# A change to a kernel

A Trainium2 kernel in raw Bass. Each change is traced through the code before it is run; then its result is given, and at the end why.

## The inputs

From the reference program:

~~~python
D_MODEL = 1024
BATCH = 1
SEQ = 256
DEPTH = 2
HEAD_DIM = 64
MLA_HEADS = 6
MLA_NOPE = 64
MLA_ROPE = 32
MLA_V = 64
MLA_QK = MLA_NOPE + MLA_ROPE
Q_LORA = 256
KV_LORA = 128
SWA_HEADS = 6
SWA_KV_HEADS = 2
SWA_GROUP = SWA_HEADS // SWA_KV_HEADS
WINDOW = 128
SB_HEADS = 4
BLOCK = 128
NUM_BUCKETS = 32
MAX_DISTANCE = 128
D_FF = 2816
ROPE_THETA = 10000.0
EPS = 1e-6
MLA_WIDTH = MLA_HEADS * MLA_V
SWA_WIDTH = SWA_HEADS * HEAD_DIM
SB_WIDTH = SB_HEADS * HEAD_DIM
D_MIX = MLA_WIDTH + SWA_WIDTH + SB_WIDTH
IN_SIZES = (Q_LORA, KV_LORA, MLA_ROPE,
            SWA_HEADS * HEAD_DIM, SWA_KV_HEADS * HEAD_DIM, SWA_KV_HEADS * HEAD_DIM,
            3 * SB_HEADS * HEAD_DIM)
D_IN = Q_LORA + KV_LORA + MLA_ROPE + (SWA_HEADS + 2 * SWA_KV_HEADS) * HEAD_DIM + 3 * SB_HEADS * HEAD_DIM
RET_HEADS = D_MODEL // 128
RET_QK_DIM = 64
RET_V_DIM = 128
RET_QK = RET_HEADS * RET_QK_DIM
RET_V = RET_HEADS * RET_V_DIM
CHUNK = 128
ROPE_BASE = 10000.0
POOL_WINDOWS = (2, 4, 8, 16)
def setup_inputs(seed=0):
    out = dict(first_inputs(seed))
    for name, value in second_inputs(seed + 1).items():
        if name != "x":
            out[name + "_2"] = value
    return out
def setup_inputs(seed=0):
    import zlib
    import numpy as np
    out = dict(_drawn_inputs(seed))
    spreads = {}
    factors = {'q_a_norm': 4.73,
     'mla_q_norm': 5.117,
     'mla_k_norm': 5.285,
     'swa_q_norm': 4.613,
     'swa_k_norm': 5.065,
     'sinks': 8.0,
     'b_ada_2': 4.198,
     'norm1_2': 8.0,
     'pool_scale_2': 3.045,
     'norm2_2': 7.736,
     'final_norm_2': 2.843}
    for name, (base, spread) in spreads.items():
        noise = np.random.default_rng([zlib.crc32(name.encode()), seed]).standard_normal(out[name].shape)
        drawn = base * np.exp(spread * noise) if base else spread * noise
        out[name] = __import__('jax').numpy.asarray(drawn.astype(out[name].dtype))
    for name, factor in factors.items():
        out[name] = (out[name] * factor).astype(out[name].dtype)
    return out
~~~

## The kernel

This version passes the check below. Parts that the changes do not touch are left out, as marked.

~~~python
from contextlib import ExitStack
import math
import numpy as np
import concourse.bass as bass
from concourse import mybir
F32 = mybir.dt.float32
F32R = mybir.dt.float32r
I32 = mybir.dt.int32
BF16 = mybir.dt.bfloat16
ALU = mybir.AluOpType
ACT = mybir.ActivationFunctionType
AX = mybir.AxisListType.X
# ... lines 13 to 17 left out
DFF = 2816
# ... lines 19 to 37 left out
STRIPS = DFF // 256
UNITS_FFN = 4 * STRIPS + 2 * STRIPS
# ... lines 40 to 55 left out
    to = [min(len(units), max(4 * e, len(units) * e // 10)) for e in (b - 1, b)]
# ... lines 57 to 73 left out
A_T = 0
# ... lines 75 to 128 left out
        g = np.log1p(-(2.0 ** (-5.0 - h)))
        d = q - row
        c2[:, C2_DECAY + 256 * h:C2_DECAY + 256 * (h + 1)] = np.where(d >= 0, np.exp(g * np.maximum(d, 0)), 0.0) * RQK ** -0.5
    for n, w in enumerate(POOLW):
        t = np.arange(SEQ)
        m = ((t[:, None] <= t[None, :]) & (t[None, :] - t[:, None] < w)) / np.minimum(t + 1.0, w)[None, :] - np.eye(SEQ)
        c2[:, C2_POOL + 384 * n:C2_POOL + 384 * n + 256] = m[0:P, :]
        c2[:, C2_POOL + 384 * n + 256:C2_POOL + 384 * (n + 1)] = m[P:, P:]
    return c, c2
V_C1, V_C2 = 240, 248
V_NORMG = 256
V_N1, V_N2, V_ON = V_NORMG + 48, V_NORMG + 64, V_NORMG + 80
V_QA, V_KVA, V_PS = V_NORMG + 96, V_NORMG + 100, V_NORMG + 102
V_ROWS2 = V_PS + 8 - 256
TRB = (6, 7, 4, 5)
# ... lines 144 to 152 stand in the diff
STRIP_BANKS = [2 * (s % 3) for s in range(7)] + [4, 6, 0, 2]
PREFETCH = 4
def need(eng, sem, value):
    if not isinstance(value, int) or value > 0:
        eng.wait_ge(sem, value)
def build(nc, A, out):
    with ExitStack() as ctx:
        def sb(name, shape, dt=F32):
            return ctx.enter_context(nc.sbuf_tensor(name, shape, dt))
        sems = {}
        def S(name):
            if name not in sems:
                sems[name] = ctx.enter_context(nc.semaphore(name))
            return sems[name]
        raw = sb("weights_raw", [P, RING, SLOT])
# ... lines 168 to 184 left out
        stat = sb("stat", [P, 96])
        sclA = sb("scale_cols", [P, 8])
        nmax = sb("neg_max", [P, 24])
        rsum = sb("row_sums", [P, 24])
        table_col = sb("table_col", [P, 1])
        esink = sb("sink_exp_t", [P, 12])[:, :]
        latg = sb("latent_gains", [P, 3])
        kvhi = sb("latent_kv_hi", [P, 1, SEQ], F32R)
        kvlo = sb("latent_kv_lo", [P, 1, SEQ], F32R)
        zero_hi = sb("zero", [P, 512], F32R)
        gate_t = sb("gate_bcast", [P, D])
        gate_r = sb("gate_rows", [8, P])
        modm = sb("mod_masked", [P, 8, 32])
        modr = sb("mod_reduced", [P, 8])
        arena = sb("arena", [P, A_END])
# ... lines 200 to 205 stand in the diff
        ones_col = con[:, C_ONES:C_ONES + 1]
        def ar(off, n):
            return arena[:, off:off + n]
        hf = ar(A_T, 1024).rearrange("p (r n) -> p r n", r=2)
        act_t = ar(A_T + 1024, 512).rearrange("p (t n) -> p t n", t=NT)
        sg_t = ar(A_T + 1536, 512).rearrange("p (t n) -> p t n", t=NT)
        gate_b = gate_t[:, :]
        gate_dram = nc.dram_tensor("gate_scratch", (N_GATES, D), F32).ap()
        modw = ar(A_MOD, MOD_RING * D).rearrange("p (r n) -> p r n", r=MOD_RING)
        xn = ar(A_X, 2048).rearrange("p (t n) -> p t n", t=NT)
        pos_i = ar(A_BIAS, 2).bitcast(I32)
        pos_q = ar(A_BIAS + 2, SEQ).bitcast(I32)
        pos_k = ar(A_BIAS + 258, 64).bitcast(I32).rearrange("p (t n) -> p t n", t=NT)
        relb, relb1 = ar(A_BIAS + 322, WH), ar(A_BIAS + 328, WH)
        posf_i, posf_q = ar(A_BIAS + 334, 2), ar(A_BIAS + 336, SEQ)
# ... lines 221 to 246 left out
        for blk in range(2):
            for l in range(DEPTH):
                m0 = MOD_FIRST[2 * blk + l]
                if blk == 0:
                    phases.append(("ffn", n, dict(f=2 * l, gu=A["w_ffn1_gu"][l], down=A["w_ffn1_down"][l], g=V_NORMG + 24 * l, mod=m0, half=0.5)))
# ... lines 252 to 254 left out
                    phases.append(("ffn", n, dict(f=2 * l + 1, gu=A["w_ffn2_gu"][l], down=A["w_ffn2_down"][l], g=V_NORMG + 24 * l + 16, mod=m0 + 6, half=0.5)))
                    n += UNITS_FFN
                else:
                    phases.append(("mid2", n, dict(l=l, g=V_N1 + 8 * l, mod=m0)))
                    n += UNITS_MID2
                    phases.append(("ffn", n, dict(f=4 + l, gu=A["w_ffn_in_2"][l], down=A["w_ffn_out_2"][l], g=V_N2 + 8 * l, mod=m0 + 3, half=1.0)))
                    n += UNITS_FFN
        def copy_mla(copy, g):
            return copy(mlaT[0:MQK, 2 * g:2 * g + 2, :].rearrange("p h n -> p (h n)"), bank[g % 4][0:MQK, :])
        def sb_z(h):
            return proj[:, h // 2, O_WQ * (h % 2):O_WQ * (h % 2) + 384]
        sb_u_pairs = [ar(A_KDUP, 768), modacc[:, 0, 0:768]]
        def sb_u(h):
            return sb_u_pairs[h // 2][:, 384 * (h % 2):384 * (h % 2 + 1)]
        total_units = n
        def sum_bank(chunk):
            return 2 + chunk if chunk < MOD_CHUNKS[0][0] else MB
# ... lines 272 to 277 stand in the diff
            return [tile[:, dst0 + c:dst0 + c + 2, :] for c in range(0, KD - dst0, 2)]
        latent_hi, latent_lo = [ahi[:, 0], kvhi], [alo[:, 0], kvlo]
        rows = ar(A_X, 3 * P).rearrange("p (t n) -> p t n", t=3)
        def load_rows(eng, first, end):
            vectors = [
                (0, 0, A["b_mod"][0].rearrange("(r n) -> r n", n=P), 72),
                (0, 72, A["b_mod"][1].rearrange("(r n) -> r n", n=P)[0:56], 56),
                (1, 0, A["b_mod"][1].rearrange("(r n) -> r n", n=P)[56:72], 16),
                (1, 16, A["b_ada_2"].rearrange("l (r n) -> (l r) n", n=P), 96),
                (1, V_C1 - P, A["c"].rearrange("a (r n) -> (a r) n", n=P), 8),
                (1, V_C2 - P, A["c_2"].rearrange("a (r n) -> (a r) n", n=P), 8),
                (2, 0, A["norm_g"].rearrange("l i (r n) -> (l i r) n", n=P), 48),
                (2, V_N1 - 256, A["norm1_2"].rearrange("l (r n) -> (l r) n", n=P), 16),
                (2, V_N2 - 256, A["norm2_2"].rearrange("l (r n) -> (l r) n", n=P), 16),
                (2, V_ON - 256, A["out_norm"].rearrange("l (r n) -> (l r) n", n=P), 16),
# ... lines 293 to 296 left out
            for tile, at, src, r in vectors[first:end]:
                eng.dma_start(rows[at:at + r, tile, :], src).then_inc(S("rows_loaded"), 16)
        block = ctx.enter_context(nc.Block())
        @block.sync
        def _(sp):
# ... lines 302 to 316 left out
            def gu_strip(n0, w, col):
                for h in range(2):
                    n = n0 + 2 * h
                    slot = n % RING
                    sp.wait_ge(S("lo_done"), n - RING + 2)
# ... lines 322 to 325 left out
            def rows_pair(n, w, k0):
                slot = n % RING
                sp.wait_ge(S("lo_done"), n - RING + 2)
# ... lines 329 to 331 left out
            def strip_pairs(n0, w, k_chunks, col, width):
                wv = w.rearrange("(k p) n -> p k n", p=P)
                for u in range(k_chunks // 2):
                    nn = n0 + u
                    if u % 2 == 0:
                        sp.wait_ge(S("lo_done"), nn - RING + 2)
                    dst = raw[:, nn % RING, 0:2 * width].rearrange("p (k n) -> p k n", k=2)
                    sp.dma_start(dst, wv[:, 2 * u:2 * u + 2, col:col + width]).then_inc(S(f"w_loaded{nn % RING // 2}"), 16)
            for kind, n0, a in phases:
                if kind == "ffn":
                    gu_strip(n0, a["gu"], 0)
                    for b in range(1, STRIPS):
# ... lines 344 to 346 left out
                    rows_pair(n0 + UNITS_FFN - 2, a["down"], 256 * (STRIPS - 1))
                elif kind == "mid1":
# ... lines 349 to 353 left out
                    sp.wait_ge(S("lo_done"), nn - RING + 2)
# ... lines 355 to 359 left out
                    sp.wait_ge(S("lo_done"), nn - RING + 2)
# ... lines 361 to 367 left out
                else:
# ... lines 369 to 371 left out
                    for k in range(0, KD, 2):
                        if k == 4:
                            nn = n0 + 48
                            sp.wait_ge(S("lo_done"), nn - RING + 2)
# ... lines 376 to 394 left out
        def _(pool):
# ... lines 396 to 412 left out
            for k, (kind, _, _) in enumerate(phases, 1):
                if kind == "ffn":
# ... lines 415 to 425 left out
        def _(act):
# ... lines 427 to 439 left out
            nc.scalar.activation(silc[:, 0:8], vec[:, V_C1:V_C1 + 8], ACT.Silu)
            nc.scalar.activation(silc[:, 8:16], vec[:, V_C2:V_C2 + 8], ACT.Silu).then_inc(S("cond_ready"), 1)
            tr, turned = [0], [0]
# ... lines 443 to 445 left out
                ins = nc.scalar.activation(xn[:, t, c], x[:, t, c], ACT.Square, scale=D ** -0.5, accum_out=stat[:, 2 * t + h:2 * t + h + 1])
                if h == 1:
                    ins.then_inc(S("ss_ready"), 1)
            def root(k, t):
                act.wait_ge(S("ms_ready"), 2 * (k - 1) + t + 1)
                nc.scalar.activation(stat[:, 4 + t:5 + t], stat[:, 4 + t:5 + t], ACT.Sqrt).then_inc(S("rms_ready"), 1)
                act.wait_ge(S("rstd_ready"), 2 * (k - 1) + t + 1)
            def scale_x(t, h, sem):
                c = slice(512 * h, 512 * (h + 1))
                nc.scalar.activation(xn[:, t, c], x[:, t, c], ACT.Copy, scale=stat[:, 6 + t:7 + t]).then_inc(S(sem), 1)
            def x_scaled(a, banks, g):
                t, c0, w = X_GROUPS[g]
                act.wait_ge(S("tr_ready"), turned[0] + 2 * t + c0 // 4 + 1)
                need(act, S("hlo_done"), tr[0] - 1)
                for i in range(w):
# ... lines 461 to 470 stand in the diff
                squares(k, 0, 0)
                squares(k, 0, 1)
                root(k, 0)
                scale_x(0, 0, "xn0_ready")
                scale_x(0, 1, "xn0_ready")
                squares(k, 1, 0)
                if after is not None:
                    split_block0(after)
                squares(k, 1, 1)
                root(k, 1)
                scale_x(1, 1, "xn1b_ready")
                if after is not None:
                    split_block1(after)
            def split_block0(after):
                kind, _, a = after
                act.wait_ge(S("scale_ready"), o_n[0])
                x_hi(0)
                x_hi(1)
                x_scaled(a, TRX_FFN if kind == "ffn" else TRX_MID, 2)
# ... lines 490 to 503 stand in the diff
                    turned[0] += by_pe
            ffn_n, x_n, o_n, mid1_n, mid2_n = [0], [0], [0], [0], [0]
            def gate_rows(half, b=MB):
                x_n[0] += 1
                act.wait_ge(S("gate_turned"), x_n[0])
                need(act, S("gate_written"), 16 * (x_n[0] - 1))
                nc.scalar.activation(gate_r[:, :], bank[b][0:8, 256:384], ACT.Copy, scale=half).then_inc(S("gate_copied"), 1)
            def rms_sqrt(name, ap):
                cnt[name] = cnt.get(name, 0) + 1
                act.wait_ge(S(name), cnt[name])
                nc.scalar.activation(ap, ap, ACT.Sqrt).then_inc(S(name + "_root"), 1)
            cnt = {}
            def prefetch(n, first=0):
                for u in range(first, PREFETCH if n < total_units else 0):
                    hi_static(n + u, SLOT)
                nc.scalar.activation(table_col[:, :], ones_col, ACT.Sqrt)
            norm_stage(1, None)
            prefetch(RING)
            act.wait_ge(S("angles_ready"), 1)
            r1 = rope1[:, :, :, :].rearrange("p a t n -> p (a t n)")
            nc.scalar.activation(r1, r1, ACT.Sin).then_inc(S("rope_ready"), 1)
            for kind, n0, a in phases:
                o_n[0] += 1
                if o_n[0] > 1:
                    norm_stage(o_n[0], (kind, n0, a))
                else:
                    split_block0((kind, n0, a))
                    split_block1((kind, n0, a))
                if kind == "ffn":
                    f = ffn_n[0]
                    ffn_n[0] += 1
                    def silu(j, end):
# ... lines 536 to 542 stand in the diff
                        nc.scalar.activation(ahi[:, j % 2].rearrange("p k n -> p (k n)"), bank[ATB][:, :], ACT.Copy)\
                            .then_inc(S("ahi_done"), 1)
                    def units(n, end):
                        for u in range(n, end):
                            hi_static(u, SLOT)
                    units(n0 + 4, n0 + 6)
                    silu(0, n0 + 4)
                    for b in range(1, STRIPS):
                        c = n0 + 4 + 6 * (b - 1)
                        if b == GATE_TURN:
                            gate_rows(a["half"])
                        units(c + 2, c + 4)
                        act_hi(b - 1, c)
                        units(c + 4, c + 8)
                        if b == STRIPS - 1 and c + 8 < total_units:
                            units(c + 8, c + 10)
                        silu(b, c + 4)
                    act_hi(STRIPS - 1, n0 + UNITS_FFN - 8)
                    prefetch(n0 + UNITS_FFN, 2)
                elif kind == "mid1":
# ... lines 563 to 702 left out
                else:
                    m = mid2_n[0]
                    mid2_n[0] += 1
                    def strip(s):
                        act.wait_ge(S("mm_done"), n0 + 4 * s + 4)
                        b = bank[STRIP_BANKS[s]]
                        if s in (4, 5):
                            for t in range(NT):
                                ins = nc.scalar.activation(ret[:, t, 512 * (s - 4):512 * (s - 3)], bank[STRIP_BANKS[s] + t][:, :], ACT.Silu)
# ... lines 712 to 768 left out
            norm_stage(o_n[0] + 1, None)
        @block.vector
        def _(dve):
# ... lines 772 to 777 left out
            def lo(slot, width, ready):
                dve.wait_ge(S("hi_done"), ready)
                V.tensor_tensor(wlo[:, slot, 0:width], raw[:, slot, 0:width], whi[:, slot, 0:width].bitcast(F32),
                                ALU.subtract).then_inc(S("lo_done"), 1)
            def lo_static(n, width):
                lo(n % RING, width, n + 1)
            V.memset(stat[:, 0:4], 0.0).then_inc(S("lo_done"), RING)
# ... lines 785 to 832 left out
            tr, turned = [0], [0]
# ... lines 834 to 854 left out
                then(V.reciprocal(ap, ap))
            def x_stats(k, t):
                dve.wait_ge(S("ss_ready"), 2 * (k - 1) + t + 1)
                V.tensor_scalar(stat[:, 4 + t:5 + t], stat[:, 2 * t:2 * t + 1], stat[:, 2 * t + 1:2 * t + 2], EPS, ALU.add, ALU.add)\
                    .then_inc(S("ms_ready"), 1)
                dve.wait_ge(S("rms_ready"), 2 * (k - 1) + t + 1)
                V.reciprocal(stat[:, 6 + t:7 + t], stat[:, 4 + t:5 + t]).then_inc(S("rstd_ready"), 1)
            def x_scale1(k):
                dve.wait_ge(S("rstd_ready"), 2 * k)
                V.tensor_scalar(xn[:, 1, 0:512], x[:, 1, 0:512], stat[:, 7:8], None, ALU.mult).then_inc(S("xn1a_ready"), 1)
            def x_scaled(a, banks, g):
                t, c0, w = X_GROUPS[g]
                dve.wait_ge(S("tr_ready"), turned[0] + 2 * t + c0 // 4 + 1)
                need(dve, S("hlo_done"), tr[0] + g - 1)
                for i in range(w):
# ... lines 870 to 879 stand in the diff
                tr[0] += len(X_GROUPS)
                turned[0] += 4
            def split_groups(dst0, chunks, scale, shift, products=None, banks=TRB, tiles=(None, None)):
                def scaled(c):
                    g = tr[0] + c // 2
                    if products is None:
                        dve.wait_ge(S("tr_ready"), turned[0] + c // 2 + 1)
                    else:
                        dve.wait_ge(S("mm_done"), products + c // 2)
                    need(dve, S("hlo_done"), g - 1)
                    for k in range(c, min(c + 2, chunks)):
                        src = bank[banks[c // 2]][:, 256 * (k - c):256 * (k - c + 1)]
                        dst = hf[:, g % 2, 256 * (k - c):256 * (k - c + 1)]
                        if shift is None:
                            ins = V.tensor_scalar(dst, src, scale[:, k:k + 1], None, ALU.mult) if scale is not None else V.tensor_copy(dst, src)
                        else:
                            ins = V.tensor_scalar(dst, src, scale[:, k:k + 1], shift[:, k:k + 1], ALU.mult, ALU.add)
                    ins.then_inc(S("hf_ready"), 1)
                def low(c):
# ... lines 899 to 905 stand in the diff
                for c in range(0, chunks, 2):
                    scaled(c)
                    if c >= 2:
                        low(c - 2)
                low(2 * ((chunks - 1) // 2))
                tr[0] += (chunks + 1) // 2
                if products is None:
                    turned[0] += (chunks + 1) // 2
            def x_gated(k, end, t, h):
                if t == 1 and h == 1:
                    dve.wait_ge(S("mm_done"), end)
                else:
                    dve.wait_ge(S("acc_done"), 3 * (k - 1) + 2 * t + h + 1)
                c = slice(512 * h, 512 * (h + 1))
                V.tensor_tensor(xn[:, t, c], bank[2 * t + h][:, :], gate_b[:, c], ALU.mult).then_inc(S("x_gated"), 1)
# ... lines 921 to 924 left out
            def boundary(k, end, after, ready):
                if after is not None:
                    for u in range(ready, PREFETCH - 1):
                        lo_static(end + u, SLOT)
                    scale_cols(after[2])
                    banks = TRX_FFN if after[0] == "ffn" else TRX_MID
# ... lines 931 to 934 left out
                x_stats(k + 1, 0)
                x_gated(k, end, 1, 0)
                x_added(k, 1, 0)
                if after is not None:
                    x_scaled(after[2], banks, 0)
                    x_scaled(after[2], banks, 1)
                    x_low(0)
                x_gated(k, end, 1, 1)
                if after is not None:
                    x_low(1)
                x_added(k, 1, 1)
                if after is not None:
                    x_low(2)
                x_stats(k + 1, 1)
                x_scale1(k + 1)
# ... lines 950 to 957 stand in the diff
                dve.wait_ge(S("mod_stored"), a["mod"] + 2)
                sc = modc[:, 8 * (a["mod"] + 1):8 * (a["mod"] + 2)]
                scales[0] += 1
                V.scalar_tensor_tensor(sclA[:, :], sc, 1.0, vec[:, a["g"]:a["g"] + 8], ALU.add, ALU.mult).then_inc(S("scale_ready"), 1)
                dve.wait_ge(S("scale_ready"), scales[0])
            dve.wait_ge(S("cond_ready"), 1)
            mod_units(range(0, 8))
            dve.wait_ge(S("x_loaded"), 16)
            V.memset(stat[:, 16:20], 0.0).then_inc(S("x_done"), X_PARTS)
            dve.wait_ge(S("pos_loaded"), 14 * 16)
            dve.wait_ge(S("const_loaded"), 16)
            V.tensor_copy(posf_i, pos_i)
            V.tensor_copy(posf_q, pos_q)
            V.tensor_copy(posf_k, pos_k)
            then(V.tensor_tensor(bstep, relb, relb1, ALU.subtract))
# ... lines 973 to 997 left out
            x_stats(1, 0)
            x_stats(1, 1)
            x_scale1(1)
            mod_store(0)
            mod_units(range(8, 16))
            for u in range(PREFETCH):
                lo_static(RING + u, SLOT)
            mod_store(1)
            phase = [0]
            ffn_n, mid1_n, mid2_n = [0], [0], [0]
            for kind, n0, a in phases:
                phase[0] += 1
                if phase[0] == 1:
                    scale_cols(a)
                    x_scaled(a, TRX_FFN, 0)
# ... lines 1013 to 1020 stand in the diff
                if kind == "ffn":
                    f = ffn_n[0]
                    ffn_n[0] += 1
                    def gated(j):
                        for t in range(NT):
# ... lines 1026 to 1032 stand in the diff
                        V.tensor_tensor(alo[:, j % 2].rearrange("p k n -> p (k n)"), bank[ATB][:, :],
                                        ahi[:, j % 2].rearrange("p k n -> p (k n)").bitcast(F32), ALU.subtract).then_inc(S("alo_done"), 1)
                    def units(n, end):
                        for u in range(n, end):
                            lo_static(u, SLOT)
                    units(n0 + 4, n0 + 6)
                    gated(0)
                    for b in range(1, STRIPS):
                        c = n0 + 4 + 6 * (b - 1)
                        units(c + 2, c + 4)
                        mod_units(mod_slot(f, b))
                        act_lo(b - 1)
                        units(c + 4, c + 8)
                        if b == STRIPS - 1 and after is not None:
                            units(end, end + 2)
                        gated(b)
                        for chunk in mod_full(f, b):
                            mod_store(chunk)
                    act_lo(STRIPS - 1)
                    boundary(phase[0], end, after, 2 if kind == "ffn" else 0)
                elif kind == "mid1":
# ... lines 1054 to 1057 left out
                    if m == 0:
                        dve.wait_ge(S("hlo_done"), tr[0])
# ... lines 1060 to 1079 left out
                    split_groups(0, 3, latg, None, banks=TRB_LATENT, tiles=(latent_hi, latent_lo))
# ... lines 1081 to 1214 left out
                    boundary(phase[0], end, after, 2 if kind == "ffn" else 0)
                else:
# ... lines 1217 to 1305 left out
                    split_groups(0, KD, None, None, banks=TRB_MERGED)
                    for u in range(4, 8):
                        lo_static(n0 + 58 + u, SLOT)
                    boundary(phase[0], end, after, 2 if kind == "ffn" else 0)
            dve.wait_ge(S("final_gain"), 16)
            for t in range(NT):
                if t == 0:
                    dve.wait_ge(S("xn0_ready"), 2 * (phase[0] + 1))
                else:
                    dve.wait_ge(S("xn1a_ready"), phase[0] + 1)
                    dve.wait_ge(S("xn1b_ready"), phase[0] + 1)
                V.tensor_tensor(xn[:, t, :], xn[:, t, :], gate_b, ALU.mult).then_inc(S("out_ready"), 1)
        @block.tensor
        def _(pe):
# ... lines 1320 to 1325 left out
            def strip_unit(slot, ready, u, last, banks, width, hi_=hhi, lo_=hlo):
                pe.wait_ge(S("lo_done"), ready)
                for k in range(2):
                    wh = whi[:, slot, k * width:(k + 1) * width]
                    wl = wlo[:, slot, k * width:(k + 1) * width]
                    for t in range(NT):
                        ins = products(bank[banks[t]][:, 0:width], 2 * u + k, t, wh, wl, u == 0 and k == 0, last and k == 1, hi_, lo_)
                ins.then_inc(S("mm_done"), 1)
            def keep_warm(count):
                for _ in range(count):
                    T.matmul(bank[5][:, :], zero_hi[:, 0:P], zero_hi[:, :], start=True, stop=True)
            def rows_unit(slot, ready, c, first, last, hi_, lo_, first_bank=0):
                pe.wait_ge(S("lo_done"), ready)
# ... lines 1339 to 1344 left out
            def last_rows(n, c, hi_, lo_):
                for t in range(NT):
                    for h in range(2):
                        for u in range(2):
                            if t == 0 and h == 0:
                                pe.wait_ge(S("lo_done"), n + u + 1)
# ... lines 1351 to 1384 left out
            tr = [0]
            def transposes(src, chunks, banks=TRB, halves=None):
                for c in range(0, chunks, 2):
                    if halves is not None and c % 4 == 0:
                        halves(c // 4)
                    for k in range(c, min(c + 2, chunks)):
                        for t in range(NT):
                            ins = T.transpose(bank[banks[c // 2]][:, 256 * (k - c) + P * t:256 * (k - c) + P * (t + 1)],
                                              src[:, t, P * k:P * (k + 1)], ident)
                    ins.then_inc(S("tr_ready"), 1)
                    tr[0] += 1
            def hT_ready(c):
                pe.wait_ge(S("hlo_done"), tr[0] - KD // 2 + c // 2 + 1)
            def gate_turn(chunk, stored, b=MB):
                pe.wait_ge(S("mod_stored"), stored)
                T.transpose(bank[b][0:8, 256:384], modc[:, 8 * chunk:8 * chunk + 8], ident).then_inc(S("gate_turned"), 1)
            ph, ffn_n, mid1_n, mid2_n = [0], [0], [0], [0]
            pe.wait_ge(S("zero_ready"), 1)
            def x_turn(t, banks):
                for h in range(2):
                    if t == 0:
                        pe.wait_ge(S("xn0_ready"), 2 * (ph[0] - 1) + h + 1)
                    else:
                        pe.wait_ge(S("xn1b_ready" if h else "xn1a_ready"), ph[0])
                    for i in range(4):
                        k = 4 * h + i
                        ins = T.transpose(bank[banks[2 * t + h]][:, P * i:P * (i + 1)], xn[:, t, P * k:P * (k + 1)], ident)
                    ins.then_inc(S("tr_ready"), 1)
            def first_strip(n, banks, trx):
# ... lines 1414 to 1422 stand in the diff
                            wl = wlo[:, (n + u) % RING, 512 * k:512 * (k + 1)]
                            ins = products(bank[banks[t]][:, :], 2 * u + k, t, wh, wl, u == 0 and k == 0, u == 3 and k == 1)
                        if t == 1:
                            ins.then_inc(S("mm_done"), 1)
                tr[0] += len(X_GROUPS)
# ... lines 1428 to 1434 stand in the diff
                    x_turn(1, trx)
# ... lines 1436 to 1443 stand in the diff
                    ffn_n[0] += 1
                    def gate_up(c, u0, u1):
                        for u in range(u0, u1):
                            strip_unit((c + u) % RING, c + u + 1, u, u == 3, GB, 512)
                    def down(c, j, u0=0, u1=2):
                        pe.wait_ge(S("alo_done"), STRIPS * f + j + 1)
                        for u in range(u0, u1):
                            rows_unit((c + u) % RING, c + u + 1, u, j == 0 and u == 0, False, ahi[:, j % 2], alo[:, j % 2])
                    def turn(j):
                        pe.wait_ge(S("act_ready"), STRIPS * f + j + 1)
                        for k in range(2):
                            for t in range(NT):
                                ins = T.transpose(bank[ATB][:, 256 * k + P * t:256 * k + P * (t + 1)], act_t[:, t, P * k:P * (k + 1)], ident)
                        ins.then_inc(S("actT_ready"), 1)
                    for b in range(1, STRIPS):
# ... lines 1459 to 1465 stand in the diff
                        for chunk in mod_full(f, b):
                            if b >= GATE_TURN:
                                pe.wait_ge(S("gate_copied"), ph[0])
                            mod_sum(chunk)
                        if b < STRIPS - 1:
                            down(c + 4, b - 1)
                    down(c + 4, STRIPS - 2, 0, 1)
                    turn(STRIPS - 1)
                    down(c + 4, STRIPS - 2, 1, 2)
                    pe.wait_ge(S("alo_done"), STRIPS * (f + 1))
                    last_rows(c + 6, 0, ahi[:, 0], alo[:, 0])
                elif kind == "mid1":
                    m = mid1_n[0]
                    mid1_n[0] += 1
                    if m == 0:
# ... lines 1481 to 1497 left out
                    pe.wait_ge(S("hlo_done"), tr[0])
# ... lines 1499 to 1503 left out
                    pe.wait_ge(S("gate_copied"), ph[0])
                    pe.wait_ge(S("strip_copied0"), 4 * m + 3)
                    pe.wait_ge(S("strip_copied1"), 4 * m + 3)
                    for u in range(2):
                        n = n0 + 14 + u
                        pe.wait_ge(S("lo_done"), n + 1)
# ... lines 1510 to 1608 left out
                else:
# ... lines 1610 to 1612 left out
                    def copied(s):
                        pe.wait_ge(S("strip2_copied0"), 11 * m + s + 1)
                        if s in by_dve:
                            pe.wait_ge(S("strip2_copied1"), 5 * m + by_dve.index(s) + 1)
# ... lines 1617 to 1628 left out
                    pe.wait_ge(S("gate_copied"), ph[0])
# ... lines 1630 to 1647 left out
                                pe.wait_ge(S("ret_probs"), RH * m + i - 1)
                            T.matmul(bank[6 + i % 2][:, 0:SEQ], k[:, 0:P], q, start=True, stop=True)
                            T.matmul(bank[6 + i % 2][:, SEQ:384], k[:, P:SEQ], q[:, P:SEQ], start=True, stop=True).then_inc(S("ret_scores"), 1)
                        if i >= 1:
                            h = i - 1
                            pe.wait_ge(S("ret_probs"), RH * m + h + 1)
                            pr = sc_t[:, h % 2, :]
                            c = slice(RV * (h % 4), RV * (h % 4 + 1))
                            v0, v1 = (v2[:, t, RV * h:RV * (h + 1)] for t in range(NT))
                            T.matmul(bank[h // 4][:, c], pr[:, 0:P], v0, start=True, stop=True)
                            T.matmul(bank[2 + h // 4][:, c], pr[:, P:2 * P], v0, start=True, stop=False)
                            T.matmul(bank[2 + h // 4][:, c], pr[:, 2 * P:3 * P], v1, start=False, stop=True).then_inc(S("ret_pv"), 1)
                    for s in range(7, 11):
                        strip(s)
                    pe.wait_ge(S("ret_ready"), m + 1)
# ... lines 1663 to 1669 stand in the diff
                        s0, s1 = (p2[:, t, P * g:P * (g + 1)] for t in range(NT))
                        T.matmul(b[:, c0:c0 + P], s0, w[:, 0:P], start=True, stop=True)
                        T.matmul(b[:, c0 + P:c0 + 2 * P], s0, w[:, P:2 * P], start=True, stop=False)
                        ins = T.matmul(b[:, c0 + P:c0 + 2 * P], s1, w[:, 2 * P:3 * P], start=False, stop=True)
                        if g % 2:
                            ins.then_inc(S("pool_ready"), 1)
                    copied(10)
                    def ret_units(k0, k1, n):
                        for k in range(k0, k1):
                            pe.wait_ge(S("hlo_done"), ret_groups - KD // 2 + k // 2 + 1)
                            rows_unit((n + k) % RING, n + k + 1, k, k == 0, k == 7, hhi, hlo)
                    ret_units(0, 4, n0 + 44)
                    pe.wait_ge(S("plo_done"), 2 * (m + 1))
                    for u in range(2):
                        n = n0 + 48 + u
                        pe.wait_ge(S("lo_done"), n + 1)
                        for k in range(2):
                            o = bank[TRB[u]][:, 256 * k:256 * (k + 1)]
                            wh, wl = (w[:, n % RING, P * k:P * (k + 1)] for w in (whi, wlo))
                            p_hi, p_lo = (pool_parts(w, n0 + 48, u)[:, 256 * k:256 * (k + 1)] for w in (whi, wlo))
                            T.matmul(o, wh, p_hi, start=True, stop=False)
                            T.matmul(o, wh, p_lo, start=False, stop=False)
                            ins = T.matmul(o, wl, p_hi, start=False, stop=True)
                        ins.then_inc(S("mm_done"), 1)
                        tr[0] += 1
                    ret_units(4, 8, n0 + 46)
# ... lines 1696 to 1702 stand in the diff
                    transposes(gates, KD, TRB_MERGED, halves=merged)
                    for u in range(6):
                        n = n0 + 58 + u
                        hT_ready(u)
                        rows_unit(n % RING, n + 1, u, u == 0, False, hhi, hlo)
                    hT_ready(6)
                    last_rows(n0 + 64, 6, hhi, hlo)
INPUTS = ["x", "c", "positions", "rel_bias", "norm_g", "w_mod", "b_mod", "w_ffn1_gu", "w_ffn1_down", "w_in", "q_a_norm",
          "kv_a_norm", "w_uq", "w_ukv", "mla_q_norm", "mla_k_norm", "swa_q_norm", "swa_k_norm", "sinks", "out_norm",
          "w_out", "w_ffn2_gu", "w_ffn2_down", "c_2", "w_ada_2", "b_ada_2", "norm1_2", "w_in_2", "w_ret_o_2",
          "w_pool_grp_2", "pool_scale_2", "w_pool_o_2", "w_out_2", "norm2_2", "w_ffn_in_2", "w_ffn_out_2", "final_norm_2"]
def kernel(**inputs):
    import concourse.bacc as bacc
    from concourse.bass_utils import run_bass_kernel_spmd
    nc = bacc.Bacc("TRN2", target_bir_lowering=False, num_devices=1)
    arrays, A = {}, {}
    con, con2 = constants()
    for name, a in [(k, inputs[k]) for k in INPUTS] + [("con", con), ("con2", con2)]:
        a = np.ascontiguousarray(a)
        arrays["in_" + name] = a
        A[name] = nc.dram_tensor("in_" + name, a.shape, mybir.dt.from_np(a.dtype), kind="ExternalInput").ap()
    out = nc.dram_tensor("out_0", (1, SEQ, D), F32, kind="ExternalOutput").ap()
# ... lines 1725 to 1727 left out
~~~

## The check

Each version is built for the chip and then run in the instruction-level simulator with its race detector on. The run must end, and the outputs must be finite and agree with the reference within bounds. A version can fail by a data race, a semaphore race, a deadlock, NaN or inf, wrong values, a read of memory that it has not written, or a refusal by the build. The simulator fills memory that was never written with NaN and refuses most reads of bytes that still belong to an earlier tile.

## Change 1, to the kernel above

~~~diff
--- before.py
+++ after.py
@@ -144,9 +144,10 @@
 TRX_FFN = (6, 7, 0, 1)
 TRX_MID = (6, 7, 4, 5)
 X_PARTS = 4
-X_GROUPS = ((0, 0, 2), (0, 2, 2), (0, 4, 4), (1, 0, 4), (1, 4, 4))
-X_GROUP_OF = ((0, 1, 2, 2), (3, 3, 4, 4))
-WARM = 8
+X_GROUPS = ((0, 0, 2), (0, 2, 2), (0, 4, 4), (1, 0, 2), (1, 2, 2), (1, 4, 4))
+X_BY_ACT = (2, 3, 4)
+X_GROUP_OF = ((0, 1, 2, 2), (3, 4, 5, 5))
+WARM = (4, 3)
 TRB_LATENT = (0, 1)
 TRB_MERGED = (4, 6, 5, 7)
 PAIR_GROUPS = ((5, 2), (7, 2), (0, 2), (2, 2), (4, 1))
@@ -200,6 +201,8 @@
         bank = [ctx.enter_context(nc.psum_tensor(f"bank{i}", [P, 512], F32)) for i in range(8)]
         GB = (4, 5)
         ATB, MB = 6, 7
+        def gu_banks(j):
+            return GB if j else (2, 3)
         ident = con[:, C_ID:C_ID + P]
         tri = con[:, C_TRI:C_TRI + P]
         ones = con[:, C_ONES:C_ONES + P]
@@ -272,6 +275,9 @@
         def x_group(g, i):
             t, c0, w = X_GROUPS[g]
             return hf[:, i % 2, 0:P * w].rearrange("p (k n) -> p k n", k=w), (slice(c0, c0 + w), slice(P * t, P * (t + 1)))
+        def x_is_scaled(eng, k, g):
+            by = [i for i in range(len(X_GROUPS)) if (i in X_BY_ACT) == (g in X_BY_ACT)]
+            eng.wait_ge(S("scaled_by_act" if g in X_BY_ACT else "scaled_by_dve"), len(by) * (k - 1) + by.index(g) + 1)
         def parts_at(tiles, c, w):
             return tiles[c // 2][:, c % 2:c % 2 + w, :].rearrange("p k n -> p (k n)")
         def hT_tiles(tile, dst0):
@@ -461,10 +467,10 @@
                     c = c0 + i
                     ins = nc.scalar.activation(hf[:, tr[0] % 2, P * i:P * (i + 1)], bank[banks[2 * t + c // 4]][:, P * (c % 4):P * (c % 4 + 1)],
                                                ACT.Identity, scale=sclA[:, c:c + 1], bias=modc[:, 8 * a["mod"] + c:8 * a["mod"] + c + 1])
-                ins.then_inc(S("hf_ready"), 1)
+                ins.then_inc(S("scaled_by_act"), 1)
             def x_hi(g):
                 src, at = x_group(g, tr[0])
-                act.wait_ge(S("hf_ready"), tr[0] + 1)
+                x_is_scaled(act, o_n[0], g)
                 nc.scalar.activation(hhi[:, at[0], at[1]], src, ACT.Copy).then_inc(S("hhi_done"), 1)
                 tr[0] += 1
             def norm_stage(k, after):
@@ -490,14 +496,15 @@
                 x_hi(2)
             def split_block1(after):
                 kind, _, a = after
-                x_scaled(a, TRX_FFN if kind == "ffn" else TRX_MID, 3)
-                x_hi(3)
-                x_hi(4)
+                for g in (3, 4):
+                    x_scaled(a, TRX_FFN if kind == "ffn" else TRX_MID, g)
+                    x_hi(g)
+                x_hi(5)
                 turned[0] += 4
             def split_groups(dst0, chunks, tiles=None, by_pe=1):
                 for c in range(0, chunks, 2):
                     w = min(2, chunks - c) * SEQ
-                    act.wait_ge(S("hf_ready"), tr[0] + 1)
+                    act.wait_ge(S("hf_ready"), tr[0] + 1 - len(X_GROUPS) * o_n[0])
                     nc.scalar.activation(parts_at(tiles or hT_tiles(hhi, dst0), c, w // SEQ),
                                          hf[:, tr[0] % 2, 0:w], ACT.Copy).then_inc(S("hhi_done"), 1)
                     tr[0] += 1
@@ -536,7 +543,7 @@
                         act.wait_ge(S("mm_done"), end)
                         need(act, S("act_ready"), STRIPS * f + j)
                         for t in range(NT):
-                            nc.scalar.activation(sg_t[:, t, :], bank[GB[t]][:, 0:256], ACT.Silu).then_inc(S("silu_done"), 1)
+                            nc.scalar.activation(sg_t[:, t, :], bank[gu_banks(j)[t]][:, 0:256], ACT.Silu).then_inc(S("silu_done"), 1)
                     def act_hi(j, used):
                         act.wait_ge(S("actT_ready"), STRIPS * f + j + 1)
                         act.wait_ge(S("mm_done"), used)
@@ -870,10 +877,10 @@
                     c = c0 + i
                     ins = V.tensor_scalar(hf[:, (tr[0] + g) % 2, P * i:P * (i + 1)], bank[banks[2 * t + c // 4]][:, P * (c % 4):P * (c % 4 + 1)],
                                           sclA[:, c:c + 1], modc[:, 8 * a["mod"] + c:8 * a["mod"] + c + 1], ALU.mult, ALU.add)
-                ins.then_inc(S("hf_ready"), 1)
+                ins.then_inc(S("scaled_by_dve"), 1)
             def x_low(g):
                 src, at = x_group(g, tr[0] + g)
-                dve.wait_ge(S("hf_ready"), tr[0] + g + 1)
+                x_is_scaled(dve, scales[0], g)
                 dve.wait_ge(S("hhi_done"), tr[0] + g + 1)
                 V.tensor_tensor(hlo[:, at[0], at[1]], src, hhi[:, at[0], at[1]].bitcast(F32), ALU.subtract).then_inc(S("hlo_done"), 1)
             def x_split_done():
@@ -899,7 +906,7 @@
                     g = tr[0] + c // 2
                     w = min(2, chunks - c) * SEQ
                     dve.wait_ge(S("hhi_done"), g + 1)
-                    dve.wait_ge(S("hf_ready"), g + 1)
+                    dve.wait_ge(S("hf_ready"), g + 1 - len(X_GROUPS) * phase[0])
                     V.tensor_tensor(parts_at(tiles[1] or hT_tiles(hlo, dst0), c, w // SEQ), hf[:, g % 2, 0:w],
                                     parts_at(tiles[0] or hT_tiles(hhi, dst0), c, w // SEQ).bitcast(F32),
                                     ALU.subtract).then_inc(S("hlo_done"), 1)
@@ -950,8 +957,9 @@
                 if after is not None:
                     lo_static(end + PREFETCH - 1, SLOT)
                     x_low(3)
-                    x_scaled(after[2], banks, 4)
+                    x_scaled(after[2], banks, 5)
                     x_low(4)
+                    x_low(5)
                     x_split_done()
             scales = [0]
             def scale_cols(a):
@@ -1013,8 +1021,9 @@
                     x_scaled(a, TRX_FFN, 1)
                     for g in range(4):
                         x_low(g)
-                    x_scaled(a, TRX_FFN, 4)
+                    x_scaled(a, TRX_FFN, 5)
                     x_low(4)
+                    x_low(5)
                     x_split_done()
                 end = n0 + {"ffn": UNITS_FFN, "mid1": UNITS_MID1, "mid2": UNITS_MID2}[kind]
                 after = phases[phase[0]] if phase[0] < len(phases) else None
@@ -1026,7 +1035,7 @@
                             dve.wait_ge(S("silu_done"), 2 * (STRIPS * f + j) + t + 1)
                             if t == 0:
                                 need(dve, S("actT_ready"), STRIPS * f + j)
-                            ins = V.tensor_tensor(act_t[:, t, :], sg_t[:, t, :], bank[GB[t]][:, 256:512], ALU.mult)
+                            ins = V.tensor_tensor(act_t[:, t, :], sg_t[:, t, :], bank[gu_banks(j)[t]][:, 256:512], ALU.mult)
                         ins.then_inc(S("act_ready"), 1)
                     def act_lo(j):
                         dve.wait_ge(S("ahi_done"), STRIPS * f + j + 1)
@@ -1414,9 +1423,9 @@
                 for t in range(NT):
                     for u in range(4):
                         if t == 0:
-                            pe.wait_ge(S("lo_done"), n + u + 1)
                             if u == 3 and trx:
                                 x_turn(1, trx)
+                            pe.wait_ge(S("lo_done"), n + u + 1)
                         pe.wait_ge(S("hlo_done"), tr[0] + X_GROUP_OF[t][u] + 1)
                         for k in range(2):
                             wh = whi[:, (n + u) % RING, 512 * k:512 * (k + 1)]
@@ -1428,7 +1437,7 @@
             for kind, n0, a in phases:
                 ph[0] += 1
                 trx = TRX_FFN if kind == "ffn" else TRX_MID
-                strip_banks = GB if kind == "ffn" else (0, 1)
+                strip_banks = gu_banks(0) if kind == "ffn" else (0, 1)
                 if ph[0] == 1:
                     mod_sum(0)
                     x_turn(0, trx)
@@ -1436,8 +1445,9 @@
                     mod_sum(1)
                     first_strip(n0, strip_banks, None)
                 else:
+                    keep_warm(WARM[0])
                     x_turn(0, trx)
-                    keep_warm(WARM)
+                    keep_warm(WARM[1])
                     first_strip(n0, strip_banks, trx)
                 if kind == "ffn":
                     f = ffn_n[0]
@@ -1459,7 +1469,8 @@
                         c = n0 + 4 + 6 * (b - 1)
                         if b == GATE_TURN:
                             gate_turn(a["mod"] + 2, MOD_CHUNKS[f][0] + sum(len(mod_full(f, e)) for e in range(1, b)))
-                        pe.wait_ge(S("act_ready"), STRIPS * f + b)
+                        if b > 1:
+                            pe.wait_ge(S("act_ready"), STRIPS * f + b)
                         gate_up(c, 0, 2)
                         turn(b - 1)
                         gate_up(c, 2, 4)
@@ -1663,7 +1674,7 @@
                     copied(8)
                     transposes(ret, KD)
                     ret_groups = tr[0]
-                    pe.wait_ge(S("hf_ready"), ret_groups - 2)
+                    pe.wait_ge(S("hf_ready"), ret_groups - 2 - len(X_GROUPS) * ph[0])
                     for g in range(4):
                         b, c0 = bank[6 + g // 2], 256 * (g % 2)
                         w = con2[:, C2_POOL + 384 * g:C2_POOL + 384 * (g + 1)]
@@ -1696,7 +1707,7 @@
                     for u in range(4):
                         n = n0 + 54 + u
                         pe.wait_ge(S("hlo_done"), tr[0] - 1 + u // 2)
-                        pe.wait_ge(S("hf_ready"), tr[0])
+                        pe.wait_ge(S("hf_ready"), tr[0] - len(X_GROUPS) * ph[0])
                         rows_unit(n % RING, n + 1, u, u == 0, u == 3, hhi, hlo, first_bank=4)
                     def merged(half):
                         pe.wait_ge(S("merged_ready"), 2 * m + half + 1)
~~~

### Trace

1. Hunks in order.
- Constants: `X_GROUPS` grows from 5 to 6 groups (t=1 becomes 2+2+4 chunks). `X_BY_ACT=(2,3,4)` is new, `X_GROUP_OF` is remapped, and `WARM` becomes (4,3).
- `gu_banks(j)`: strip 0 uses banks (2,3), later strips use GB (4,5).
- `x_is_scaled`: waits on the new semaphores `scaled_by_act` and `scaled_by_dve`.
- ACT: the `x_scaled` increment, `x_hi` wait, `split_block1` loop, `split_groups` hf_ready offset and silu banks change.
- DVE: the `x_scaled` increment, `x_low` wait, `low` offset, boundary and phase-1 order (`x_scaled(5)`, `x_low(5)`), and gated banks change.
- PE: `x_turn(1)` moves ahead of the `lo_done` wait, strip banks change, four warm matmuls move before `x_turn(0)`, the `act_ready` wait is dropped at b=1, and two hf_ready waits are offset.

2. Group geometry. Groups 3 and 4 are (1,0,2) and (1,2,2), both with c//4=0, so both read `banks[2]` at columns 0-255 and 256-511. Group 5 (1,4,4) reads `banks[3]`. Width 4 gives 512 columns, the hf row width. For t=1, `X_GROUP_OF` gives u=0 (chunks 0,1) group 3, u=1 group 4, and u=2,3 group 5. The coverage is exact.

3. New semaphore counts. For ACT, `by`=[2,3,4]; for DVE, [0,1,5]. In phase k=1, ACT's increments 1,2,3 come from groups 2,3,4, matching 3*(k-1)+index+1. DVE issues 0,1,5 in that order. At k=4 the targets are 10,11,12. Can two engines meet one wait? No: each name has one incrementing engine.

4. Which k is used? ACT raises `o_n[0]` before `norm_stage(o_n[0], ...)`, so `x_hi` uses the new phase. DVE uses `scales[0]`, raised in `scale_cols(after[2])`, before the boundary's x_low calls; it is k+1 there. In phase 1, `scale_cols(a)` makes it 1. Both agree.

5. Old hf_ready counts. All x increments left that semaphore: 6 per phase. ACT split_groups subtracts 6*o_n, DVE `low` 6*phase, and PE 6*ph, each after that phase's x split has added six to its `tr`. DVE phase 1: `x_split_done` gives tr=6. In a mid phase p, the first split group has tr=6p+s, so the wait is s+1, matching s earlier split increments. PE's `ret_groups - 2 - 6*ph` is the same identity. Any hf_ready use in omitted lines is unseen.

6. hf double buffer, base B. DVE x_scaled(0) needs hlo_done B-1 and x_scaled(1) needs B. ACT group 2 needs B+1, group 3 B+2, group 4 B+3, and DVE group 5 B+4. Group g overwrites the buffer of g-2, whose low completion is count B+g-1. Before `x_scaled(5)`, DVE has issued x_low(0..3), giving B+4. No buffer is overwritten early, with even B or odd B.

7. Does the split cycle? DVE x_low(3) needs ACT x_scaled(3) and x_hi(3). These need tr_ready +3 and hlo_done B+2, both available. Then x_scaled(5) needs tr_ready +4. ACT group 4 needs tr_ready +3 and B+3, already supplied by x_low(2). x_low(4) follows x_hi(4); ACT x_hi(5) waits for DVE's group 5, issued before x_low(4). No cycle arises. Phase 1 runs x_low 0-3, x_scaled 5, x_low 4, 5 and is likewise free.

8. `x_turn(1)` before `lo_done`. It needs xn1a and xn1b at ph. DVE x_scale1 precedes `lo_static(end+3)`, and ACT's `scale_x(1,1)` depends on x_scaled(2), x_hi(2) and statistics, none on unit 3's low part. The move only removes a dependency. Its banks 0,1 (ffn) were read by x_gated(k,0,*) before xn1a, while of banks 4,5 (mid) bank 5 is treated in step 10.

9. Strip 0 in banks 2,3 for ph≥2. Bank 2 holds the previous accumulator for t=1,h=0, read by `x_gated(k, end, 1, 0)`. Could PE overwrite it first? The first product waits hlo_done B+1, from x_low(0), which DVE issues after that x_gated; VectorE's queue is strict FIFO, and the PSUM page of the Trainium skill states this for ScalarE, VectorE and GpSimdE. FIFO alone is issue order, but the Trainium skill's VectorE page says the next op starts only once the pipe is empty, and a held wait chain also exists: x_low(0) waits x_hi(0), which follows scaled_by_dve from x_scaled(0), issued after x_gated. Thus the read has drained long before. Bank 3 is first written in the t=1 loop, after x_turn(1) waited xn1a, signalled by x_scale1, itself behind `rstd_ready` and x_gated(1,1). Covered.

10. Warm matmuls in bank 5, now unguarded by xn0_ready. After an ffn, bank 5's last readers are silu(10) and gated(10). `turn(STRIPS - 1)` waits act_ready for strip 10, which follows both. After mid2, bank 5 is TRB_MERGED[2]; `hT_ready(6)` requires every low group, hence its scaled reads. The end of mid1 is left out, so its bank-5 readers are not printed.

11. Phase 1 with banks 2,3. `sum_bank` places mod sums 0 and 1 in 2+chunk, so banks 2 and 3. Is mod_store(1) finished before the first strip? `scale_cols` waits `mod_stored` ≥ a["mod"]+2 on DVE before x_scaled(0), and PE waits for hlo_done 1 after that. Both stores are complete.

12. b=1 gate_up without act_ready. It writes banks 4,5, while strip 0 is being read in 2,3. Previously first_strip wrote 4,5 under the same hlo waits, and it still precedes this gate_up on PE. At b=2 the wait is 11f+2, covering strip 1's reads; at b=10 it covers strip 9. `turn(0)` keeps its own wait of 11f+1 before reading act_t.

13. Later overwrite of 2,3: `down(c+4, 0)` starts accumulators in banks 0-3 but waits alo_done 11f+1. That follows ahi, actT, turn(0), act_ready, gated(0) and silu(0). The chain closes it. Silu and gated both use `gu_banks(j)`, so reader and writer agree; silu(0) waits mm_done n0+4, reached only after the t=1 increments.

14. Weight units: gate_up at b=1 needs units n0+4 and n0+5, made by ACT and DVE before silu(0)/gated(0). gate_up(2,4) comes after turn(0), whose act_ready precedes the c+2 units in DVE's stream, as silu(0) does in ACT's. No loop of waits arises. Operands remain legal: ACT and DVE read one fp32 PSUM bank each.

15. Weighing: no fault was found. The riskiest new access is strip 0 writing banks 2 and 3; `hlo_done` behind x_low(0) and `xn1a_ready` inside x_turn(1) close it, and `mod_stored` closes phase 1. The residue is omitted mid1 code around bank 5 and possible unseen hf_ready waits. The forecast is a pass.

Verdict before the run: it passes the check (chance of passing: 86 in 100).

### Result

The version passed the check. It also gave the right result on a Trainium2 chip.

## Why change 1 passed

A near version failed with a semaphore race:

~~~text
SemaphoreRace: Activation (I-1565) waits for semaphore $136 hf_ready >= 5, which can be met by Activation (I-1563) (incremented it to 5) and also by DVE (I-4895) (incremented it to 6): on hardware the wait may pass after either.
~~~

From that version to this one (the hunks that bear on the fault; 4 others are left out):

~~~diff
--- before.py
+++ after.py
@@ -146,4 +146,5 @@
 X_PARTS = 4
 X_GROUPS = ((0, 0, 2), (0, 2, 2), (0, 4, 4), (1, 0, 2), (1, 2, 2), (1, 4, 4))
+X_BY_ACT = (2, 3, 4)
 X_GROUP_OF = ((0, 1, 2, 2), (3, 4, 5, 5))
 WARM = (4, 3)
@@ -275,4 +276,7 @@
             t, c0, w = X_GROUPS[g]
             return hf[:, i % 2, 0:P * w].rearrange("p (k n) -> p k n", k=w), (slice(c0, c0 + w), slice(P * t, P * (t + 1)))
+        def x_is_scaled(eng, k, g):
+            by = [i for i in range(len(X_GROUPS)) if (i in X_BY_ACT) == (g in X_BY_ACT)]
+            eng.wait_ge(S("scaled_by_act" if g in X_BY_ACT else "scaled_by_dve"), len(by) * (k - 1) + by.index(g) + 1)
         def parts_at(tiles, c, w):
             return tiles[c // 2][:, c % 2:c % 2 + w, :].rearrange("p k n -> p (k n)")
@@ -464,8 +468,8 @@
                     ins = nc.scalar.activation(hf[:, tr[0] % 2, P * i:P * (i + 1)], bank[banks[2 * t + c // 4]][:, P * (c % 4):P * (c % 4 + 1)],
                                                ACT.Identity, scale=sclA[:, c:c + 1], bias=modc[:, 8 * a["mod"] + c:8 * a["mod"] + c + 1])
-                ins.then_inc(S("hf_ready"), 1)
+                ins.then_inc(S("scaled_by_act"), 1)
             def x_hi(g):
                 src, at = x_group(g, tr[0])
-                act.wait_ge(S("hf_ready"), tr[0] + 1)
+                x_is_scaled(act, o_n[0], g)
                 nc.scalar.activation(hhi[:, at[0], at[1]], src, ACT.Copy).then_inc(S("hhi_done"), 1)
                 tr[0] += 1
@@ -874,8 +878,8 @@
                     ins = V.tensor_scalar(hf[:, (tr[0] + g) % 2, P * i:P * (i + 1)], bank[banks[2 * t + c // 4]][:, P * (c % 4):P * (c % 4 + 1)],
                                           sclA[:, c:c + 1], modc[:, 8 * a["mod"] + c:8 * a["mod"] + c + 1], ALU.mult, ALU.add)
-                ins.then_inc(S("hf_ready"), 1)
+                ins.then_inc(S("scaled_by_dve"), 1)
             def x_low(g):
                 src, at = x_group(g, tr[0] + g)
-                dve.wait_ge(S("hf_ready"), tr[0] + g + 1)
+                x_is_scaled(dve, scales[0], g)
                 dve.wait_ge(S("hhi_done"), tr[0] + g + 1)
                 V.tensor_tensor(hlo[:, at[0], at[1]], src, hhi[:, at[0], at[1]].bitcast(F32), ALU.subtract).then_inc(S("hlo_done"), 1)
~~~

The easiest place to break is the sixth group. ACT now scales groups 2, 3 and 4, and DVE scales 0, 1 and 5. DVE issues `x_scaled(5)` after `x_low(3)`, which needs `x_hi(3)` but nothing from group 4. ACT's group 4 needs `hlo_done` B+3 and `tr_ready` +3, and nothing from group 5. So the two scalings are unordered.

In the near version both added to `hf_ready`, and `x_hi(4)` waited for `tr[0] + 1`, which is 5 in the first phase. That is the message's wait: ACT's increment to 5 is group 4, DVE's to 6 group 5, since the four increments before them are groups 0 to 3. If DVE came first, the count would reach 5 with group 4 unfinished, and `x_hi(4)` could read stale `hf`.

Here `x_is_scaled(act, o_n[0], g)` waits on `scaled_by_act`, raised by one engine only. Group 4 is its third increment, `len(by) * (k - 1) + by.index(g) + 1` = 3 for k=1. DVE's groups use `scaled_by_dve`.

The kernel before the change was safe because ACT's last group was 3, and `x_low(3)` waited for its scaling and its high part before DVE issued `x_scaled(a, TRX_FFN, 4)`.

The rule behind the message, where each increment adds 1 as here: an increment that a wait does not count must be ordered after the wait or after the increments that it counts.

The trace in hindsight. The forecast was right. Step 3 decided it: "each name has one incrementing engine". It did not follow why a shared count would fail, although step 7 lists the separate needs of groups 4 and 5. Recounting gives the same values: targets 10, 11, 12 at k=4; `hlo_done` B+1, B+2, B+3 for ACT and B+4 for group 5; `tr_ready` +3 and +4; `act_ready` 11f+2 at b=2. Step 9 overstates one page: the Trainium skill's VectorE page adds that a next op that is not held starts earlier, so an empty pipe is not a general guarantee, and the wait chain it names starts from the same issue order.

Step 11 rested on lines left out: the value of `MOD_CHUNKS` is not printed, so "banks 2 and 3" for sums 0 and 1 is an unmarked guess, and so is the target of the `mod_stored` wait, which comes from `MOD_FIRST`. Step 10 marked the missing mid1 readers of bank 5. The pass in simulator and on the chip leaves neither doubt a visible failure.

To carry over. When a split of work into groups changes which engine does the last ones, check for every wait on a shared counter that each increment it does not count is ordered after the wait or after the increments it counts. If one is not, as with DVE's group 5 at the wait for ACT's group 4, giving each engine its own semaphore and its own recounted targets removes the race.
